# A change to a kernel

A Trainium2 kernel in Tile. Each change is traced through the code before it is run; then its result is given, and at the end why.

## The inputs

From the reference program:

~~~python
D_MODEL = 2048
BATCH = 1
SEQ = 256
DEPTH = 2
GRID_W = 64
CTX_LEN = 256
MIX = D_MODEL
N_MIXERS = 4
BR = MIX // N_MIXERS
S5_GSIZE = 16
S5_GROUPS = BR // S5_GSIZE
S5_STATE = 64
HY_ORDER = 2
HY_EMB = 33
HY_BANDS = (HY_EMB - 1) // 2
HY_FFN = 64
HY_SHORT = 3
HY_FAST_DECAY = 0.3
HY_SLOW_DECAY = 1.5
HY_TARGET = 1e-2
RET_HEADS = 4
RET_DK = BR // RET_HEADS
RET_DV = BR // RET_HEADS
RET_CHUNK = 128
GLA_HEADS = 4
GLA_KW = BR // 2
GLA_DK = GLA_KW // GLA_HEADS
GLA_DV = BR // GLA_HEADS
GLA_LR = 16
GLA_TAU = 16.0
GLA_CHUNK = 64
ROPE_BASE = 10000.0
EPS = 1e-6
SEGMENTS = (
    ('s5_u', BR), ('s5_g', BR),
    ('hy_x', 3 * BR), ('hy_g', BR),
    ('ret_q', RET_HEADS * RET_DK), ('ret_k', RET_HEADS * RET_DK), ('ret_v', BR), ('ret_g', BR),
    ('gla_q', GLA_KW), ('gla_k', GLA_KW), ('gla_v', BR), ('gla_lr', 2 * GLA_LR), ('gla_g', BR),
)
SEG_NAMES = tuple(name for name, _ in SEGMENTS)
IN_W = sum(size for _, size in SEGMENTS)
F32 = jnp.float32
~~~

The reference program's inputs, by name, type and shape:

~~~text
x: float32 [1, 256, 2048]
c: float32 [1, 2048]
ctx: float32 [1, 256, 2048]
c_ctx: float32 [2048]
norm_w: float32 [2, 2048]
ada_w: float32 [2, 2048, 6144]
ada_b: float32 [2, 6144]
w_in: float32 [2, 2048, 6688]
w_out: float32 [2, 2048, 2048]
s5_a_re: float32 [2, 2, 32, 64]
s5_a_im: float32 [2, 2, 32, 64]
s5_log_dt: float32 [2, 2, 32]
s5_b_re: float32 [2, 2, 32, 64, 16]
s5_b_im: float32 [2, 2, 32, 64, 16]
s5_c_re: float32 [2, 2, 32, 16, 64]
s5_c_im: float32 [2, 2, 32, 16, 64]
s5_d: float32 [2, 512]
s5_glu_w: float32 [2, 512, 512]
s5_glu_b: float32 [2, 512]
hy_conv_w: float32 [2, 3, 1536]
hy_conv_b: float32 [2, 1536]
hy_w1: float32 [2, 33, 64]
hy_b1: float32 [2, 64]
hy_f1: float32 [2, 64]
hy_w2: float32 [2, 64, 64]
hy_b2: float32 [2, 64]
hy_f2: float32 [2, 64]
hy_w3: float32 [2, 64, 64]
hy_b3: float32 [2, 64]
hy_f3: float32 [2, 64]
hy_w4: float32 [2, 64, 2048]
hy_bias: float32 [2, 2, 512]
ret_norm_w: float32 [2, 512]
gla_gate_w: float32 [2, 2, 16, 256]
gla_gate_b: float32 [2, 2, 256]
gla_norm_w: float32 [2, 512]
final_norm_w: float32 [2048]
~~~

## The kernel

This version passes the check below. Parts that the changes do not touch are left out, as marked.

~~~python
import math
from contextlib import ExitStack
import numpy as np
import concourse.bass as bass
import concourse.tile as tile
from concourse import mybir
from concourse._compat import with_exitstack
F32 = mybir.dt.float32
F32R = mybir.dt.float32r
I32 = mybir.dt.int32
AF = mybir.ActivationFunctionType
OP = mybir.AluOpType
PSUM = bass.MemoryType.PSUM
DRAM = bass.MemoryType.DRAM
D = 2048
KT = D // 128
IN_W = 6688
LC = 256
T = 512
OFF = {'s5_u': 0, 's5_g': 512, 'hy_x': 1024, 'hy_g': 2560, 'ret_q': 3072, 'ret_k': 3584, 'ret_v': 4096,
       'ret_g': 4608, 'gla_q': 5120, 'gla_k': 5376, 'gla_v': 5632, 'gla_lr': 6144, 'gla_g': 6176}
EPS = 1e-6
MAGIC = 12582912.0
# ... lines 24 to 28 left out
PI = float(np.nextafter(np.float32(math.pi), np.float32(0)))
def constants():
    f8 = np.float64
    c = {}
    c['ident'] = np.eye(128)
    c['ones'] = np.ones((128, 128))
    m = np.arange(256, dtype=f8)
    w = 2 * np.pi * (m + 0.5) / 512
# ... lines 37 to 59 left out
    for h in range(4):
        g = 1.0 - 2.0 ** (-5.0 - h)
        d = s[None, :] - s[:, None]
        ll = g ** np.abs(d) + (d == 0)
        cl = g ** (256 + d) + g ** (256 - d)
        rm[h, 0] = ll.reshape(2, 128, 256).transpose(1, 0, 2)
        rm[h, 1] = cl.reshape(2, 128, 256).transpose(1, 0, 2)
    c['rmask'] = rm * 128 ** -0.5
    inv = 10000.0 ** (-np.arange(32, dtype=f8) / 32)
    pos = np.arange(256)
    al = np.concatenate([(pos // 64)[:, None] * inv, (pos % 64)[:, None] * inv], axis=-1)
    ac = pos[:, None] * (10000.0 ** (-np.arange(64, dtype=f8) / 64))
    ang = np.concatenate([ac, al], 0).T
    c['rope'] = np.stack([np.concatenate([np.cos(ang)] * 2, 0), np.concatenate([-np.sin(ang), np.sin(ang)], 0)], 1)
    sm = np.ones((128, 512))
    sm[:, ::64] = 0
    c['smask'] = sm
    s64 = np.arange(64)
    gm = np.stack([s64[:, None] <= s64[None, :], s64[:, None] >= s64[None, :]], 1)
    c['qidx'] = np.broadcast_to(np.arange(64, dtype=f8), (128, 64))
    md = np.zeros((128, 16))
    for q in range(4):
        md[q * 32:q * 32 + 16] = np.eye(16)
    c['mdiag'] = md
    c = {k: np.ascontiguousarray(v, dtype=np.float32) for k, v in c.items()}
    c['gmask'] = np.ascontiguousarray(np.concatenate([gm, gm], 0).astype(np.int32))
    return c
STAGES = (0, 1, 2, 4, 6, 8)
GRP, GRP0 = 4, 2
MARK = lambda label: None
LAST = ['']
def mark(label):
    LAST[0] = label
    MARK(label)
class Net:
    def __init__(self, ctx, tc, I, C):
        self.tc, self.nc, self.I, self.C = tc, tc.nc, I, C
        nc = tc.nc
        self.kp = ctx.enter_context(tc.tile_pool(name="kp", bufs=1))
        self.sm = ctx.enter_context(tc.tile_pool(name="sm", bufs=2))
        self.tp = ctx.enter_context(tc.tile_pool(name="tp", bufs=2))
        self.ps = ctx.enter_context(tc.tile_pool(name="ps", bufs=4, space=PSUM))
        self.dr = ctx.enter_context(tc.tile_pool(name="dr", bufs=2, space=DRAM))
        self.wp = ctx.enter_context(tc.tile_pool(name="wp", bufs=4))
        self.hp = ctx.enter_context(tc.tile_pool(name="hp", bufs=32))
        kp = self.kp
        self.K = {}
        for k in ('ident', 'ones', 'qidx', 'mdiag', 'gmask'):
            a = C[k]
            t = kp.tile(list(a.shape), I32 if k == 'gmask' else F32, name="c_" + k)
            nc.scalar.dma_start(t, a)
            self.K[k] = t
        self.eps = kp.tile([128, 1], F32, name="eps")
        nc.vector.memset(self.eps, EPS)
        self.hpi = kp.tile([128, 1], F32, name="hpi")
        nc.vector.memset(self.hpi, math.pi / 2)
        self.bg = iter(())
        self.cur = 'A'
    def t2(self):
        return self.tp.tile([128, 512], F32, name="m" + self.cur, tag="m" + self.cur, bufs=NM[self.cur])
    def trt(self):
        return self.tp.tile([128, 512], F32, name="tr", tag="tr", bufs=NTR)
    def hs(self, dt=F32R):
        return self.hp.tile([128, 512], dt, name="hs", tag="hs", bufs=32)
    def const2(self, ap):
        t = self.t2()
        n = 1
        for d in ap.shape[1:]:
            n *= d
        v = t[:ap.shape[0], :n]
        if len(ap.shape) > 2:
            ap = ap.rearrange("p a b -> p (a b)")
        self.nc.scalar.dma_start(v, ap)
        return v
    def pm(self):
        return self.ps.tile([128, 512], F32, name="p" + self.cur, tag="p" + self.cur, bufs=2)
    def pj(self):
        return self.ps.tile([128, 512], F32, name="pj", tag="pj", bufs=3)
    def cp(self, out, in_, eng='s'):
        if eng == 's':
            self.nc.scalar.copy(out, in_)
        elif eng == 'v':
            self.nc.vector.tensor_copy(out, in_)
        else:
            self.nc.gpsimd.tensor_copy(out, in_)
    def tt(self, out, a, b, op, eng='v'):
        (self.nc.vector if eng == 'v' else self.nc.gpsimd).tensor_tensor(out, a, b, op=op)
    def mul(self, out, a, b, eng='v'):
        self.tt(out, a, b, OP.mult, eng)
    def add(self, out, a, b, eng='v'):
        self.tt(out, a, b, OP.add, eng)
    def sub(self, out, a, b, eng='v'):
        self.tt(out, a, b, OP.subtract, eng)
    def stt(self, out, in0, scalar, in1, op0=OP.mult, op1=OP.add):
        self.nc.vector.scalar_tensor_tensor(out, in0, scalar, in1, op0=op0, op1=op1)
    def mm(self, out, lhsT, rhs, start=True, stop=True):
        self.nc.tensor.matmul(out, lhsT, rhs, start=start, stop=stop)
    def tr(self, out, in_):
        p = in_.shape[0]
        self.nc.tensor.transpose(out, in_, self.K['ident'][:p, :p])
    def reduce_2pi(self, r, x, n):
        nc = self.nc
        nc.vector.tensor_scalar(n, x, 1.0 / (2 * math.pi), MAGIC, op0=OP.mult, op1=OP.add)
        nc.vector.tensor_scalar(n, n, MAGIC, None, op0=OP.subtract)
        self.stt(r, n, -C1, x)
        self.stt(r, n, -C2, r)
        self.stt(r, n, -C3, r)
        nc.vector.tensor_scalar(r, r, PI, -PI, op0=OP.min, op1=OP.max)
    def exp_acc(self, out, x, n, r, ni):
        nc = self.nc
        nc.vector.tensor_scalar(out, x, -104.0, 89.0, op0=OP.max, op1=OP.min)
        x = out
        nc.vector.tensor_scalar(n, x, 1.0 / math.log(2.0), MAGIC, op0=OP.mult, op1=OP.add)
        nc.vector.tensor_scalar(n, n, MAGIC, -127.0, op0=OP.subtract, op1=OP.max)
        nc.vector.tensor_scalar(n, n, 128.0, None, op0=OP.min)
        self.stt(r, n, -L1, x)
        self.stt(r, n, -L2, r)
        nc.vector.tensor_scalar(out, r, 1.0 / 5040, None, op0=OP.mult)
        for k in (720, 120, 24, 6, 2, 1):
            self.stt(out, out, 1.0 / k, r, op0=OP.add, op1=OP.mult)
        nc.vector.tensor_scalar(n, n, 127.0, None, op0=OP.add)
        self.cp(ni, n, 'v')
        nc.vector.tensor_scalar(ni, ni, 23, None, op0=OP.logical_shift_left)
        self.stt(out, out, 1.0, ni.bitcast(F32), op0=OP.add, op1=OP.mult)
    def rsqrt_mean(self, r, ss, n, c0=0, g=1):
        r, ss = (x.rearrange("p (g c) -> p g c", g=g)[:, :, c0:] for x in (r, ss))
        self.nc.scalar.activation(r, ss, AF.Sqrt, bias=self.eps[:r.shape[0]], scale=1.0 / n)
        self.nc.vector.reciprocal(r, r)
    VEC = {'norm_w': (0, 16), 'glu_b': (16, 4), 'conv_w': (20, 36), 'conv_b': (56, 12), 'hy_bias': (68, 8),
           'ret_norm': (76, 4), 'gla_norm': (80, 4), 'gate_b': (84, 4)}
    def vectors(self, i):
        nc, I = self.nc, self.I
        rows = self.t2()[:, :128]
        src = {'norm_w': I['norm_w'][i], 'glu_b': I['s5_glu_b'][i], 'conv_w': I['hy_conv_w'][i].rearrange("a b -> (a b)"),
               'conv_b': I['hy_conv_b'][i], 'hy_bias': I['hy_bias'][i].rearrange("a b -> (a b)"),
               'ret_norm': I['ret_norm_w'][i], 'gla_norm': I['gla_norm_w'][i],
               'gate_b': I['gla_gate_b'][i].rearrange("a b -> (a b)")}
        for k, (o, n) in self.VEC.items():
            nc.scalar.dma_start(rows[o:o + n], src[k].rearrange("(n p) -> n p", p=128))
        p = self.pm()
        self.tr(p[:, :88], rows[:88])
        v = self.sm.tile([128, 88], F32, name="vec")
        self.cp(v, p[:, :88])
        return v
    def gla(self, i, v, qd, kd_, vd, lrs, lat_only, y_cb):
        mark(f'gla{i}')
        nc, K = self.nc, self.K
        pl = self.pm()
# ... lines 208 to 222 left out
        for ct in range(2):
# ... lines 224 to 227 left out
            for a in range(2):
                nc.sync.dma_start(vt[a].rearrange("p (t c) -> p t c", t=2),
                                  vd[a * 256:(a + 1) * 256, ct * 256:(ct + 1) * 256].rearrange("(t p) c -> p t c", p=128))
            vv = lambda t, h2: vt[t // 2][:, (t % 2) * 256 + h2 * 128:(t % 2) * 256 + (h2 + 1) * 128]
            QS, KS, QI, SLOT = {}, {}, {}, {}
            for d in range(2):
# ... lines 234 to 243 left out
                if d == 0:
                    nc.vector.tensor_tensor_scan(b, smask, m, initial=0.0, op0=OP.mult, op1=OP.add)
                else:
                    nc.vector.tensor_tensor_scan(b[:, ::-1], smask, m[:, ::-1], initial=0.0, op0=OP.mult, op1=OP.add)
                bv = b.rearrange("p (c t) -> p c t", t=64)
                ref, last = (31, 63) if d == 0 else (32, 0)
# ... lines 250 to 259 left out
                dec = self.sm.tile([128, 8], F32, name="dec")
# ... lines 261 to 271 left out
                S = [self.t2(), self.t2()]
# ... lines 273 to 291 left out
            ss = self.sm.tile([128, 8], F32, name="gss")
            o = {}
            for t in tts:
# ... lines 295 to 301 left out
                for h2 in range(2):
                    for d in range(2):
                        for c2 in range(2):
                            cs = slice(c2 * 64, (c2 + 1) * 64)
                            nc.vector.copy_predicated(bd[cs, d, h2, cs], K['gmask'][cs, d, :], pav[h2][cs, d, :])
                at = self.t2()
                atv = at[:, :256].rearrange("p (h t) -> p h t", h=2)
# ... lines 309 to 311 left out
                for h2 in range(2):
                    po = self.pm()
                    hs = slice(h2 * 64, (h2 + 1) * 64)
                    hc = slice(0, 128)
                    todo = [(c2, 2 * t + c2, d) for c2 in range(2) for d in range(2) if 2 * t + c2 in SLOT[d]]
                    self.mm(po[:, hc], atv[:, h2, :], vv(t, h2), start=True, stop=not todo)
                    for n, (c2, c, d) in enumerate(todo):
                        self.mm(po[c2 * 64:(c2 + 1) * 64, hc], QI[d][hs, c * 64:(c + 1) * 64], SLOT[d][c][hs],
                                start=False, stop=n == len(todo) - 1 or todo[n + 1][0] != c2)
                    o[t, h2] = oo[:, (t % 2) * 256 + h2 * 128:(t % 2) * 256 + (h2 + 1) * 128]
                    self.norm_part(po[:, hc], o[t, h2], ss[:, h2 * 4 + t:h2 * 4 + t + 1])
# ... lines 323 to 325 left out
    def norm_part(self, po, o, ss):
        j = self.sm.tile([128, 128], F32, name="junk")
        self.nc.scalar.activation(j, po, AF.Square, accum_out=ss)
        self.cp(o, po)
    def norm_out(self, o, r, lo, h, y_cb):
        p = self.pm()
        for n, x in enumerate(o):
            self.nc.vector.tensor_scalar(x, x, r[:, n:n + 1], None, op0=OP.mult)
            self.tr(p[:, lo + n * 128:lo + (n + 1) * 128], x)
        y_cb(h, p)
    def ret(self, qd, kd, vd, lat_only, y_cb):
        mark(f'ret{int(lat_only)}')
        nc = self.nc
        cosT, sinT = self.t2(), self.t2()
# ... lines 340 to 343 left out
        for h in range(4):
            qk = []
            for xd, lo in ((qd, lat), (kd, 0)):
# ... lines 347 to 352 left out
                self.add(x[:, lo:], x[:, lo:], sw[:, lo:])
                qk.append(x)
            q, k = qk
            vt = self.t2()
# ... lines 357 to 369 left out
            ss = self.sm.tile([128, 4], F32, name="rss")
            po = self.pm()
            for t in tts:
                src = [('cc', 0), ('cc', 1)] if t < 2 else [('cl', 0), ('cl', 1), ('ll', 0), ('ll', 1)]
                for n, (key, s) in enumerate(src):
                    s4 = s + (2 if key == 'll' else 0)
                    self.mm(po[:, t * 128:(t + 1) * 128], att[key][:, s * 256 + (t % 2) * 128:s * 256 + (t % 2 + 1) * 128],
# ... lines 377 to 389 left out
    def hy_filters(self, i):
        nc, I, K = self.nc, self.I, self.K
        mark(f'hyf{i}')
        sv = self.sm.tile([128, 6], F32, name="hyv", bufs=1)
# ... lines 394 to 418 left out
        nc, I, K = self.nc, self.I, self.K
# ... lines 420 to 471 left out
    def hy_conv(self, v, ct, p, lat_only):
        nc = self.nc
        wo, bo = self.VEC['conv_w'][0], self.VEC['conv_b'][0]
        w = [v[:, wo + j * 12 + ct:wo + j * 12 + ct + 1] for j in range(3)]
        x = self.trt()
        n = 256 if lat_only else 512
        nc.scalar.activation(x[:, :n], p[:, :n], AF.Identity, bias=v[:, bo + ct:bo + ct + 1], scale=w[1])
        xs, pv = (a[:, :n].rearrange("p (s t) -> p s t", t=256) for a in (x, p))
        self.stt(xs[:, :, 1:], pv[:, :, :-1], w[0], xs[:, :, 1:])
        self.stt(xs[:, :, :-1], pv[:, :, 1:], w[2], xs[:, :, :-1])
        return x
    def hyena(self, i, v, kfd, xd, lat_only, y_cb):
# ... lines 484 to 494 left out
        for o in range(2):
            for s in range(ns):
# ... lines 497 to 510 left out
                Y = {}
# ... lines 512 to 553 left out
    def cmul(self, orr, oi, ar, ai, br, bi, t1, t2, eng=('v', 'v')):
        e0, e1 = eng
        self.mul(orr, ar, br, e0)
        self.mul(t1, ai, bi, e0)
        self.sub(orr, orr, t1, e0)
        self.mul(oi, ar, bi, e1)
        self.mul(t2, ai, br, e1)
        self.add(oi, oi, t2, e1)
    def s5_params(self, i):
        mark(f's5par{i}')
        nc, I, K = self.nc, self.I, self.K
        P = {}
# ... lines 566 to 569 left out
        ld = self.sm.tile([32, 2], F32, name="s5ld", bufs=1)
# ... lines 571 to 576 left out
        sa, sb, sc = (self.t2().rearrange("p (k g) -> p k g", g=32) for _ in range(3))
        a_re, a_im, dt, lam, mag, th, r, n, sn, cs, den, t1, co_re, co_im, nr, t8 = (sa[:, k] for k in range(16))
        prm = self.sm.tile([128, 2, 32], F32, name="s5prm", bufs=1)
# ... lines 580 to 593 left out
        nc.scalar.activation(cs, t1, AF.Sin, scale=-1.0, bias=self.hpi)
        nc.vector.tensor_scalar(t1, r, 8.0, None, op0=OP.mult)
        self.reduce_2pi(ph, t1, n)
        pr, pi = sb[:, 0:9], sc[:, 0:9]
        nc.vector.memset(pr[:, 0], 1.0)
        nc.vector.memset(pi[:, 0], 0.0)
        self.mul(pr[:, 1], mag, cs)
        self.mul(pi[:, 1], mag, sn)
        for m in (1, 2, 4):
            b = lambda x: x[:, m:m + 1].to_broadcast([128, m, 32])
            ta, tc = sb[:, 9:9 + m], sc[:, 9:9 + m]
            self.cmul(pr[:, m + 1:2 * m + 1], pi[:, m + 1:2 * m + 1], pr[:, 1:m + 1], pi[:, 1:m + 1], b(pr), b(pi), ta, tc)
        nc.vector.tensor_scalar(nr, pr[:, 1], 1.0, None, op0=OP.subtract)
# ... lines 607 to 618 left out
        py, px = (self.t2().rearrange("p (r g t) -> p r g t", r=2, t=8) for _ in range(2))
        lo, hi = slice(0, 64), slice(64, 128)
        for ri, w in ((0, pr), (1, pi)):
            up = lambda h, s: w[h, s].rearrange("p t g -> p g t")
            self.cp(py[lo, ri], up(lo, slice(0, 8)), 'v')
            self.cp(py[hi, ri], up(hi, slice(7, None, -1)), 'v')
# ... lines 625 to 632 left out
        cbr = self.sm.tile([128, 33, 16], F32, name="cbr", bufs=1)
        cbi = self.sm.tile([128, 33, 16], F32, name="cbi", bufs=1)
        nc.vector.memset(cbr[:, 32], 0.0)
        nc.vector.memset(cbi[:, 32], 0.0)
        bc = lambda x: x[:, :, None].to_broadcast([128, 32, 16])
        g3 = lambda x: x.rearrange("p (g i) -> p g i", i=16)
        t3, t4 = self.t2(), self.t2()
        self.cmul(cbr[:, :32], cbi[:, :32], g3(braw[0]), g3(braw[1]), bc(co_re), bc(co_im), g3(t3), g3(t4))
        P['cb'] = (cbr, cbi)
        dq = self.sm.tile([128, 8], F32, name="s5d", bufs=1)
# ... lines 643 to 649 left out
        for k in ('s5_c_re', 's5_c_im'):
# ... lines 651 to 659 left out
            self.cp(y, p)
            P['c'].append(y.rearrange("p (g o) -> p g o", o=16))
        return P
    def s5_gen(self, i, P, hb):
        mark(f's5gen{i}')
        nc, K = self.nc, self.K
        g0 = hb * 4
        gs = slice(g0, g0 + 4)
        v4 = lambda x: x.rearrange("p (g o t) -> p g o t", g=4, o=16)
        bo = lambda x: x[:, gs, :, None].to_broadcast([128, 4, 16, 8])
        bt = lambda x: x[:, gs, None, :].to_broadcast([128, 4, 16, 8])
        ta, tb = self.t2(), self.t2()
        wr, wi, xr, xi = (self.t2() for _ in range(4))
# ... lines 673 to 702 left out
        self.add(kcv[:, 7], kcv[:, 7], pv[0][:, 0])
        self.stt(kcv[:, 7], K['mdiag'], P['dq'][:, hb:hb + 1], kcv[:, 7])
        kd = self.dr.tile([128, 240], F32, name="kd")
        nc.sync.dma_start(kd, kc[:, :240])
        M = self.t2()
        for q in range(4):
            src = bass.AP(tensor=kd.tensor, offset=kd.offset + q * 32 * 240, ap=[[240, 16], [16, 8], [1, 128]])
            nc.sync.dma_start(M[:, q * 128:(q + 1) * 128], src)
        Ws = []
        for x in (xr, xi):
# ... lines 713 to 716 left out
            self.cp(w, p)
            Ws.append(w)
        t1, snp, rho = (self.t2() for _ in range(3))
        ang, cs = t1[:, :256], t1[:, 256:]
        sn = snp[:, :256]
        v = lambda x: x.rearrange("p (g q) -> p g q", q=64)
        self.mul(v(ang), K['qidx'][:, None, :].to_broadcast([128, 4, 64]), P['ph'][:, gs, None].to_broadcast([128, 4, 64]), 'g')
        self.reduce_2pi(ang, ang, snp[:, 256:])
        nc.scalar.activation(sn, ang, AF.Sin)
        nc.scalar.activation(ang, ang, AF.Abs)
        nc.scalar.activation(cs, ang, AF.Sin, scale=-1.0, bias=self.hpi)
        nc.gpsimd.tensor_scalar(snp[:, 256:], sn, -1.0, 0.0, op0=OP.mult, op1=OP.add)
        rv = rho.rearrange("p (r g q) -> p r g q", r=2, q=64)
        for r in range(2):
# ... lines 731 to 733 left out
    def s5_run(self, u, G, lat_only, y):
        mark(f's5run{int(lat_only)}')
        nc = self.nc
        p = self.pm()
        for q in range(4):
            uq = u[:, q * 64:(q + 1) * 64]
            ur = uq.rearrange("p (s c) -> p s c", s=2)[:, :, ::-1]
            for ri in range(2):
# ... lines 742 to 744 left out
                self.mm(o[64:].rearrange("p (s c) -> p s c", s=2), w[:, 64:], ur)
        r2 = lambda x: x.rearrange("p (r f) -> p r f", r=2)
        csb = G['cs'][:, None, :].to_broadcast([128, 2, 256])
        snb = r2(G['snp'])
# ... lines 749 to 753 left out
        c = self.t2()
        nc.vector.tensor_tensor_scan(c, G['rho'], a, initial=0.0, op0=OP.mult, op1=OP.add)
        self.mul(r2(a), r2(c), csb)
        self.mul(r2(b), r2(c)[:, ::-1], snb, 'g')
# ... lines 758 to 766 left out
        py = self.pm()
# ... lines 768 to 783 left out
    def s5_store_u(self, ud):
        def f(ct, p):
            x = self.trt()
            self.cp(x.rearrange("p (t q) -> p t q", t=8)[:, ::-1], p.rearrange("p (q t) -> p t q", t=8))
            self.nc.sync.dma_start(ud[ct * 8:(ct + 1) * 8].rearrange("g (i t) q -> (g i) (t q)", t=8), x)
        return f
    def s5_mix(self, i, P, v, ud, lat_only, y_cb):
        nc, I = self.nc, self.I
        nq = 32 if lat_only else 64
        yd = self.dr.tile([32, 128, nq], F32, name=f"yd{i}", bufs=1)
        for b in range(4):
            U = self.t2()
            nc.sync.dma_start(U.rearrange("p (g q) -> p g q", g=8), ud[b * 8:(b + 1) * 8].rearrange("g p q -> p g q"))
            y = self.t2()
            for h in range(2):
                G = self.s5_gen(i, P, 2 * b + h)
                self.s5_run(U[:, h * 256:(h + 1) * 256], G, lat_only, y[:, h * 4 * nq:(h + 1) * 4 * nq])
            nc.sync.dma_start(yd[b * 8:(b + 1) * 8].rearrange("g p q -> p g q"), y[:, :8 * nq].rearrange("p (g q) -> p g q", g=8))
        mark(f's5glu{i}')
        g = []
        n = 8 * nq
        gb = self.VEC['glu_b'][0]
        for ct in range(4):
            y = self.t2()
            nc.sync.dma_start(y[:, :n], yd[ct * 8:(ct + 1) * 8].rearrange("g (o t) q -> (g o) (t q)", t=8))
            nc.scalar.activation(y[:, :n], y[:, :n], AF.Gelu_apprx_tanh)
            g.append(y)
        w = []
        for k in range(4):
            x = self.t2()
            nc.sync.dma_start(x, I['s5_glu_w'][i, k * 128:(k + 1) * 128])
            w.append(x)
        for ct in range(4):
            p = self.pm()
# ... lines 818 to 821 left out
            o = self.t2()
            tq = lambda x: x[:, :n].rearrange("p (t q) -> p t q", t=8)
            self.mul(o[:, :n].rearrange("p (q t) -> p t q", t=8), tq(g[ct]), tq(s))
            y_cb(ct, o)
    def s5_test(self, i, v, u_src, lat_only, wo):
        ud = self.dr.tile([32, 128, 64], F32, name="ud")
        for ct in range(4):
            x = u_src(ct)
            p = self.pm()
            self.nc.vector.tensor_copy(p, x)
            self.s5_store_u(ud)(ct, p)
        def cb(ct, o):
            p = self.pm()
            lo = 256 if lat_only else 0
            self.cp(p[:, lo:], o[:, :512 - lo])
            wo(ct, p)
        P = self.s5_params(i)
        self.s5_mix(i, P, v, ud, lat_only, cb)
    def split(self, hi, lo, x):
        self.nc.scalar.copy(hi, x)
        self.nc.vector.tensor_tensor(lo, x, hi.bitcast(F32), op=OP.subtract)
    def raw(self):
        return self.wp.tile([128, 2, 272], F32, name="raw", tag="raw", bufs=NRAW)
    def whl(self, tag):
        return self.wp.tile([128, 2, 272], F32R, name=tag, tag=tag, bufs=NHL)
    def wpart(self, src, r0, c0, w, step=True):
        raw = self.raw()[:, :, :w]
        self.nc.sync.dma_start(raw, src[r0:r0 + 256, c0:c0 + w].rearrange("(k p) c -> p k c", p=128))
        hi, lo = self.whl('whi')[:, :, :w], self.whl('wlo')[:, :, :w]
        self.split(hi, lo, raw)
        if step:
            self.step()
        return hi, lo
    def step(self, n=1):
        lab = LAST[0]
        for _ in range(n):
            next(self.bg, None)
        mark(lab)
    def proj_part(self, W, kq, c0, ps, t0, first, last, step=True):
        hi, lo = self.wpart(W, kq * 256, c0, 256, step)
        for j in range(2):
            cs = slice(j * 128, (j + 1) * 128)
            o = ps[j][:, t0:]
            for k in range(2):
                xh, xl = self.hh[kq * 2 + k][:, t0:], self.hl[kq * 2 + k][:, t0:]
                self.mm(o, hi[:, k, cs], xh, start=first and k == 0, stop=False)
                self.mm(o, hi[:, k, cs], xl, start=False, stop=False)
                self.mm(o, lo[:, k, cs], xh, start=False, stop=last and k == 1)
    def proj_t(self, W, c0, ncol, t0, cb):
        mark(f'pt{int(t0 > 0)}@{c0}')
        for a in range(0, ncol, 256):
            ps = [self.pj(), self.pj()]
            for kq in range(8):
                self.proj_part(W, kq, c0 + a, ps, t0, kq == 0, kq == 7)
            for j in range(2):
                cb(a // 128 + j, ps[j])
    def proj_n(self, W, c0, w, toks, cb, banks=None, order=range(8), step=True):
        mark(f'pn{len(toks)}@{c0}')
        per = 512 // w
        banks = [b() for b in banks or [self.pj] * (-(-len(toks) // per))]
        for nq, kq in enumerate(order):
            hi, lo = self.wpart(W, kq * 256, c0, w, step)
            for n, t in enumerate(toks):
                tk = slice(t * 128, (t + 1) * 128)
                o = banks[n // per][:, n % per * w:(n % per + 1) * w]
                for k in range(2):
                    kk = kq * 2 + k
                    mm = lambda a, b, start, stop: self.nc.tensor.matmul(o, a, b, start=start, stop=stop, skip_group_check=per > 1)
                    mm(self.hh[kk][:, tk], hi[:, k], nq == 0 and k == 0 and n % per == 0, False)
                    mm(self.hh[kk][:, tk], lo[:, k], False, False)
                    mm(self.hl[kk][:, tk], hi[:, k], False, nq == 7 and k == 1)
        for n, t in enumerate(toks):
            cb(t, banks[n // per][:, n % per * w:(n % per + 1) * w])
    def silu_c(self):
        nc = self.nc
        sc = self.kp.tile([128, KT, 32], F32, name="sc")
        nc.vector.memset(sc, 0.0)
        c2 = self.kp.tile([128, 2, KT], F32, name="c2")
        nc.sync.dma_start(c2[:, 0], self.I['c'].rearrange("b (p k) -> p (b k)", k=KT))
        nc.sync.dma_start(c2[:, 1], self.I['c_ctx'].rearrange("(p k) -> p k", k=KT))
        nc.scalar.activation(sc[:, :, 0:2], c2.rearrange("p v k -> p k v"), AF.Silu)
        self.sc = sc
    def ada(self, i, cols, n, group, done):
        nc = self.nc
        w = n // 2
        p = self.ps.tile([128, 512], F32, name="pa", tag="pa", bufs=1)[:, :w]
        src = self.I['ada_w'][i].rearrange("(p k) c -> p k c", k=KT)
        wl = min(n, 512)
        nk = 512 // wl
        loads = [(k, s, a) for k in range(0, KT, nk) for s in range(2) for a in range(0, n, wl)]
        todo = []
        for m, (k, s, a) in enumerate(loads):
            mark(f'ada{i}')
            x = self.raw().rearrange("p a b -> p (a b)")[:, :512].rearrange("p (k c) -> p k c", k=nk)
            nc.sync.dma_start(x, src[:, k:k + nk, cols[s] + a:cols[s] + a + wl])
            for dk in range(nk):
                for b in range(0, wl, w):
                    todo.append((2 * s + (a + b) // w, k + dk, x[:, dk, b:b + w]))
            if (m + 1) % group == 0:
                for j, kk, xx in todo:
                    self.mm(p[j * 32:(j + 1) * 32], self.sc[:, kk], xx, start=kk == 0, stop=kk == KT - 1)
                todo = []
            if m < len(loads) - 1:
                yield
        r = self.sm.tile([128, 512], F32, name="adr", bufs=1)[:, :w]
        self.cp(r, p)
        done(r)
        yield
    def ada_cols(self, r, adab, k0, m):
        n = r.shape[1] // 128
        p = self.ps.tile([128, 512], F32, name="pa", tag="pa", bufs=1)
        for s in range(n):
            self.tr(p[:, s * 128:(s + 1) * 128], r[:, s * 128:(s + 1) * 128])
        pv = p[:, :n * 128].rearrange("p (s j w) -> p j s w", s=n, w=32)
        for sec in range(2):
            b = adab[:, sec * 16 + k0:sec * 16 + k0 + 2 * n].rearrange("p (j s) -> p j s", s=n)[:, :, :, None].to_broadcast([128, 2, n, 2])
            mv = m[:, sec, k0:k0 + 2 * n].rearrange("p (j s) v -> p j s v", s=n)
            self.add(mv, pv[:, 2 * sec:2 * sec + 2, :, 0:2], b)
    def ada_feat(self, i, f0, n, m, adab, group=GRP):
        return self.ada(i, (f0, 2048 + f0), n, group, lambda r: self.ada_cols(r, adab, f0 // 128, m))
    def ada_gate(self, i):
        def done(r):
            self.nc.sync.dma_start(self.gd[i], r)
        return self.ada(i, (4096, 5120), 1024, GRP, done)
    def gate_row(self, i, v, j):
        nc = self.nc
        x, b = self.t2(), self.t2()
        nc.sync.dma_start(x, self.gd[i][j * 32 + v].partition_broadcast(128))
        nc.sync.dma_start(b, self.I['ada_b'][i, 4096 + j * 512:4096 + (j + 1) * 512].partition_broadcast(128))
        self.add(x, x, b, 'g')
        return x
    def adab_cols(self, i):
        rows = self.t2()[:48, :128]
        self.nc.scalar.dma_start(rows, self.I['ada_b'][i].rearrange("(n p) -> n p", p=128))
        p = self.pm()
        self.tr(p[:, :48], rows)
        b = self.sm.tile([128, 48], F32, name="adab")
        self.cp(b, p[:, :48], 'v')
        return b
    def sumsq(self, ss, n, x):
        j = self.trt()[:, :x.shape[1]]
        self.nc.scalar.activation(j, x, AF.Square, accum_out=ss[:, n:n + 1])
    def rstd(self, ss):
        nt = ss.shape[1]
        s = self.sm.tile([128, 4], F32, name="xs1")[:, :nt]
        self.nc.vector.reduce_sum(s, ss, axis=mybir.AxisListType.X)
        r = self.sm.tile([128, 4], F32, name="xrs")[:, :nt]
        self.rsqrt_mean(r, s, D)
        return r
    def rrow(self, rs):
        p = self.pm()
        for t in range(4):
            d = self.sm.tile([128, 128], F32, name="junk")
            self.nc.vector.tensor_scalar(d, self.K['ident'], rs[:, t:t + 1], None, op0=OP.mult)
            self.mm(p[:, t * 128:(t + 1) * 128], self.K['ones'], d)
        x = self.t2()
        self.cp(x, p)
        return x
    def warm_sqrt(self, ss):
        j = self.sm.tile([128, 1], F32, name="warm")
        self.nc.scalar.activation(j, ss[:, 0, 0:1], AF.Sqrt, bias=self.eps, scale=1.0 / D)
    def make_h(self, k, x, m, vec, rrow):
        mark('makeh')
        nc = self.nc
        a = self.sm.tile([128, 2], F32, name="acol", bufs=4)
        self.stt(a, m[:, 1, k], 1.0, vec[:, k:k + 1].to_broadcast([128, 2]), op0=OP.add, op1=OP.mult)
        f = self.trt()
        halves = ((1, slice(0, 256)), (0, slice(256, 512)))
        for v, ts in halves:
            self.stt(f[:, ts], x[:, ts], a[:, v:v + 1], rrow[:, ts], op0=OP.mult, op1=OP.mult)
        hi, lo = self.hs(), self.hs()
        for v, ts in halves:
            b = m[:, 0, k, v:v + 1]
            nc.scalar.activation(hi[:, ts], f[:, ts], AF.Identity, bias=b)
            self.stt(lo[:, ts], f[:, ts], b, hi[:, ts].bitcast(F32), op0=OP.add, op1=OP.subtract)
        self.hh.append(hi)
        self.hl.append(lo)
    def y_put(self, lat):
        lo = 256 if lat else 0
        self.ys = self.dr.tile([16, 128, 512], F32, name="ys")
        def put(k, x):
            self.nc.sync.dma_start(self.ys[k, :, :512 - lo], x[:, :512 - lo])
        def y_from_psum(base):
            def f(h, p):
                x = self.t2()
                self.cp(x[:, lo:], p[:, lo:])
                put(base + h, x[:, lo:])
            return f
        return put, y_from_psum
    def spill(self, dst, t0, scale=None):
        def f(j, p):
            x = self.trt()
            if scale:
                self.nc.scalar.mul(x[:, t0:], p[:, t0:], scale)
            else:
                self.cp(x[:, t0:], p[:, t0:])
            self.nc.sync.dma_start(dst[j * 128:(j + 1) * 128, t0:], x[:, t0:])
        return f
    def spill_n(self, dst, c0, w):
        def f(t, p):
            x = self.trt()
            self.cp(x[:, :w], p[:, :w])
            self.nc.sync.dma_start(dst[t * 128:(t + 1) * 128, c0:c0 + w], x[:, :w])
        return f
    def dram(self, name, a, b):
        return self.dr.tile([a, b], F32, name=name)
    def qk_units(self, lat):
        lo = 256 if lat else 0
        self.ud, self.gq, self.gk = self.dr.tile([32, 128, 64], F32, name="ud"), self.dram("gq", 256, 512), self.dram("gk", 256, 512)
        self.rq, self.rk = self.dram("rq", 512, 512), self.dram("rk", 512, 512)
        return [('s5_u', 512, 0, self.s5_store_u(self.ud)), ('gla_q', 256, lo, self.spill(self.gq, lo, 0.125)),
                ('gla_k', 256, 0, self.spill(self.gk, 0)), ('ret_q', 512, lo, self.spill(self.rq, lo)),
                ('ret_k', 512, 0, self.spill(self.rk, 0))]
    def layer0_qk(self, xT, m, adab, vec, rrow, between):
        W = self.I['w_in'][0]
        units = [(OFF[n] + a, a // 128, cb) for n, w, _, cb in self.qk_units(False) for a in range(0, w, 256)]
        part = {}
        bounds = STAGES
        stage = lambda f: self.ada_feat(0, bounds[f] * 256, (bounds[f + 1] - bounds[f]) * 256, m, adab, 1 if f == 0 else GRP0)
        for _ in stage(0):
            pass
        last = len(bounds) - 2
        for f in range(last + 1):
            kqs = range(bounds[f], bounds[f + 1])
# ... lines 1046 to 1048 left out
            if f < last:
                self.bg = stage(f + 1)
                steps = (bounds[f + 2] - bounds[f + 1]) * 16 // (len(units) * len(kqs))
            between(f)
            for n, (c0, j0, cb) in enumerate(units):
                bank = self.pj if n % 2 == 0 else self.pm
                self.cur = 'B'
                ps = [bank(), bank()]
                mark(f'qk{f}')
                for kq in kqs:
                    self.proj_part(W, kq, c0, ps, 0, kq == kqs[0], kq == kqs[-1], False)
                    self.step(steps)
                for j in range(2):
                    if f == 0:
                        part[n, j] = self.t2()
                        self.cp(part[n, j], ps[j])
                    else:
                        self.add(part[n, j], part[n, j], ps[j])
                    if f == last:
                        cb(j0 + j, part[n, j])
            for _ in self.bg:
                pass
    def layer(self, i, vec, P, kfd, before_gates):
        nc, I = self.nc, self.I
        lat = i == 1
        W = I['w_in'][i]
# ... lines 1075 to 1078 left out
        if lat:
            units = self.qk_units(lat)
            proj = lambda k: self.proj_t(W, OFF[units[k][0]], *units[k][1:])
            proj(0)
        self.cur = 'A'
# ... lines 1084 to 1089 left out
        def ev(t, p):
            x = self.trt()
            self.cp(x[:, :240], p[:, :240])
            nc.sync.dma_start(vd[t * 128:(t + 1) * 128, 272:], x[:, :240])
            x = self.sm.tile([128, 32], F32, name="lrn", bufs=4)
            self.cp(x, p[:, 240:272], 'v')
            lrs[t] = x
# ... lines 1097 to 1110 left out
        def hx(j, p):
            x = self.hy_conv(vec, j, p[:, lo:], lat)
            nc.sync.dma_start(xd[j * 128:(j + 1) * 128, :n], x[:, :n])
        self.proj_t(W, OFF['hy_x'], 1536, lo, hx)
        self.cur = 'B'
        self.hyena(i, vec, kfd, xd, lat, lambda ct, o: put(4 + ct, o))
        self.cur = 'A'
        before_gates()
        y = {}
        def gate(base, nv):
            def f(j, p):
                s = self.trt()
                nc.scalar.activation(s[:, :n], p[:, lo:], AF.Silu)
                o = y[base + j] = self.t2()
                o = o[:, :n]
                nc.sync.dma_start(o, self.ys[base + j, :, :n])
                if nv is None:
                    self.mul(o, o, s[:, :n])
                else:
                    c = self.VEC[nv][0] + j
                    self.stt(o, o, vec[:, c:c + 1], s[:, :n], op1=OP.mult)
            return f
        self.proj_t(W, OFF['s5_g'], 512, lo, gate(0, None))
        self.proj_t(W, OFF['gla_g'], 512, lo, gate(12, 'gla_norm'))
        self.proj_t(W, OFF['ret_g'], 512, lo, gate(8, 'ret_norm'))
        self.proj_t(W, OFF['hy_g'], 512, lo, gate(4, None))
        mark(f'ysplit{i}')
        self.hh, self.hl = [None] * 16, [None] * 16
        for k in (0, 1, 2, 3, 12, 13, 14, 15, 8, 9, 10, 11, 4, 5, 6, 7):
            hi, l_ = self.hs(), self.hs()
            self.split(hi[:, :n], l_[:, :n], y[k][:, :n])
            self.hh[k], self.hl[k] = hi, l_
    WKQ = (0, 1, 6, 7, 4, 5, 2, 3)
    def w_out(self, i, c, toks, t0, x, gt, ss, step=True):
        cs = slice(c % 2 * 256, (c % 2 + 1) * 256)
        mark(f'wout{i}')
        def res(t, p):
            xx = x(t, c // 2)[:, cs]
            j = self.trt()[:, :256]
            self.mul(j, p[:, :256], gt[1 if t + t0 < 2 else 0][:, cs])
            self.add(xx, xx, j, 'v' if c == 7 else 'g')
            self.sumsq(ss[:, t], c, xx)
        self.proj_n(self.I['w_out'][i], c * 256, 256, toks, res, order=self.WKQ, step=step)
    def run(self, out):
        nc, I, tc = self.nc, self.I, self.tc
        self.gd = [self.dr.tile([128, 512], F32, name=f"gd{i}", bufs=1) for i in range(2)]
        kfd = [self.dr.tile([2, 2, 2, 128, 512], F32, name=f"kfd{i}", bufs=1) for i in range(2)]
        x1d = self.dr.tile([256, 2048], F32, name="x1d", bufs=1)
        src = lambda t: I['ctx'][0, t * 128:(t + 1) * 128] if t < 2 else I['x'][0, (t - 2) * 128:(t - 1) * 128]
        self.silu_c()
        self.cur = 'B'
        rows = []
        for t in range(4):
            r = [self.t2() for _ in range(4)]
            for c in range(4):
                nc.sync.dma_start(r[c], src(t)[:, c * 512:(c + 1) * 512])
            rows.append(r)
        self.cur = 'A'
        vec = [self.vectors(0), self.vectors(1)]
        adab = [self.adab_cols(0), self.adab_cols(1)]
        m = [self.sm.tile([128, 2, 16, 2], F32, name=f"mod{i}", bufs=1) for i in range(2)]
        hk = self.hy_kf(0, kfd[0])
        ss = self.sm.tile([128, 4, 8], F32, name="xss")
        for t in range(4):
            for c in range(4):
                self.sumsq(ss[:, t], c, rows[t][c])
        rrow = self.rrow(self.rstd(ss[:, :, :4]))
        self.cur = 'B'
        xT = []
        for k in range(KT):
            p = self.pm()
            for t in range(4):
                self.tr(p[:, t * 128:(t + 1) * 128], rows[t][k // 4][:, (k % 4) * 128:(k % 4 + 1) * 128])
            x = self.hs(F32)
            self.cp(x, p, 's' if k % 2 else 'v')
            xT.append(x)
        self.hh, self.hl = [], []
        Ps = {}
        def between(f):
            self.cur = 'A'
            if f == 1:
                for _ in hk:
                    pass
            if f == 1:
                Ps[0] = self.s5_params(0)
        self.layer0_qk(xT, m[0], adab[0], vec[0], rrow, between)
        def background():
            yield from self.ada_gate(0)
            for q in range(4):
                yield from self.ada_feat(1, q * 512, 512, m[1], adab[1])
            yield from self.ada_gate(1)
        self.bg = background()
        nxt = {}
        self.layer(0, vec[0], Ps[0], kfd[0], lambda: nxt.update({v: self.gate_row(0, v, 0) for v in (1, 0)}))
        x1, xT = {}, []
        def x0(t, c):
            if (t, c) not in x1:
                cur, self.cur = self.cur, 'B'
                x1[t, c] = self.t2()
                self.cur = cur
                nc.sync.dma_start(x1[t, c], src(t)[:, c * 512:(c + 1) * 512])
            return x1[t, c]
        ss = self.sm.tile([128, 4, 8], F32, name="xss")
        for c in range(8):
            self.cur = 'A'
            if c % 2 == 0:
                gt, nxt = nxt, {v: self.gate_row(0, v, c // 2 + 1) for v in (1, 0)} if c < 6 else None
            if c == 6:
                self.warm_sqrt(ss)
            self.w_out(0, c, range(4), 0, x0, gt, ss, c < 6)
            if c % 2:
                for t in (2, 3):
                    nc.sync.dma_start(x1d[(t - 2) * 128:(t - 1) * 128, c // 2 * 512:(c // 2 + 1) * 512], x1[t, c // 2])
            self.cur = 'B'
            for k in (2 * c, 2 * c + 1):
# ... lines 1226 to 1229 left out
                self.cp(x, p, 's' if k % 2 else 'v')
                xT.append(x)
            self.cur = 'A'
            if c == 0:
# ... lines 1234 to 1239 left out
        self.hh, self.hl = [], []
        for k in range(KT):
            self.make_h(k, xT[k], m[1], vec[1], rrow)
        nxt = {}
        self.layer(1, vec[1], Ps[1], kfd[1], lambda: nxt.update({0: self.gate_row(1, 0, 0)}))
        x2 = {}
        def xl(t, c):
            if (t, c) not in x2:
                cur, self.cur = self.cur, 'B'
                x2[t, c] = self.t2()
                self.cur = cur
                nc.sync.dma_start(x2[t, c], x1d[t * 128:(t + 1) * 128, c * 512:(c + 1) * 512])
            return x2[t, c]
        ss = self.sm.tile([128, 2, 8], F32, name="xs2")
        for c in range(8):
            if c == 6:
                self.warm_sqrt(ss)
            if c % 2 == 0:
                gt, nxt = nxt, {0: self.gate_row(1, 0, c // 2 + 1)} if c < 6 else None
                fw = self.t2()
                nc.scalar.dma_start(fw, I['final_norm_w'][c // 2 * 512:(c // 2 + 1) * 512].partition_broadcast(128))
            self.w_out(1, c, range(2), 2, xl, gt, ss)
            cs = slice(c % 2 * 256, (c % 2 + 1) * 256)
            for t in range(2):
                xx = x2[t, c // 2][:, cs]
                self.mul(xx, xx, fw[:, cs], 'v' if c == 7 else 'g')
        mark('final')
        rs = self.rstd(ss)
        for t in range(2):
            for c in range(4):
                x, r = x2[t, c], rs[:, t:t + 1]
                if c == 2:
                    nc.scalar.mul(x, x, r)
                else:
                    nc.vector.tensor_scalar(x, x, r, None, op0=OP.mult)
                (nc.sync if c % 2 else nc.scalar).dma_start(out[0, t * 128:(t + 1) * 128, c * 512:(c + 1) * 512], x)
@with_exitstack
def tile_kernel(ctx: ExitStack, tc: tile.TileContext, I, C, out):
    N = Net(ctx, tc, I, C)
    N.run(out)
NM = {'A': 16, 'B': 20}
NTR, NRAW, NHL = 5, 9, 6
def kernel(**inputs):
    import concourse.bacc as _bacc
    from concourse.bass_utils import run_bass_kernel_spmd as _run
    nc = _bacc.Bacc("TRN2", target_bir_lowering=False, num_devices=1)
    arrays, I, C = {}, {}, {}
    for pre, src, dst in (("in_", inputs, I), ("const_", constants(), C)):
        for name, a in src.items():
            a = np.ascontiguousarray(a)
            arrays[f"{pre}{name}_dram"] = a
            dst[name] = nc.dram_tensor(f"{pre}{name}_dram", a.shape, mybir.dt.from_np(a.dtype), kind="ExternalInput").ap()
    out = nc.dram_tensor("out_0_dram", (1, 256, D), F32, kind="ExternalOutput").ap()
    with tile.TileContext(nc, schedule_with_timeline_sim=True) as tc:
        tile_kernel(tc, I, C, out)
    r = _run(nc, [arrays], core_ids=[0])
    return r.results[0]["out_0_dram"]
~~~

## The check

Each version is built for the chip and then run in the instruction-level simulator with its race detector on. The run must end, and the outputs must be finite and agree with the reference within bounds. A version can fail by a data race, a semaphore race, a deadlock, NaN or inf, wrong values, a read of memory that it has not written, or a refusal by the build. The simulator fills memory that was never written with NaN and refuses most reads of bytes that still belong to an earlier tile. Tile gives a tile its slot at its first write; tiles of one tag take their slots in the order in which the code first writes them, while other ready work may be reordered; a deadlock over slots is found when the kernel is built. The race detector takes semaphore waits and drains, with what follows from them, as order. Queue order serves between TensorE's matmuls and transposes, except in the row-tile case below; on another engine it does not order a compute instruction's write after an earlier compute instruction's read, whatever the distance. It also counts as data races, when nothing orders them, two engines on one PSUM bank and 32-partition quadrant, reads included; two matmuls from different row tiles of one tiling mode into one bank and quadrant; and two Pool instructions in which different Q7 cores both read or both write the same 16 partitions, the cores being counted from each operand's start partition. A wait on an engine's compute instruction covers its earlier compute instructions. Most reads of SBUF or PSUM bytes last written under another tensor's name are refused, padding included.

## Change 1, to the kernel above

~~~diff
--- before.py
+++ after.py
@@ -81,6 +81,7 @@
     for q in range(4):
         md[q * 32:q * 32 + 16] = np.eye(16)
     c['mdiag'] = md
+    c['ones1'] = np.broadcast_to(np.eye(2, 32), (128, 2, 32))
     c = {k: np.ascontiguousarray(v, dtype=np.float32) for k, v in c.items()}
     c['gmask'] = np.ascontiguousarray(np.concatenate([gm, gm], 0).astype(np.int32))
     return c
@@ -101,10 +102,11 @@
         self.ps = ctx.enter_context(tc.tile_pool(name="ps", bufs=4, space=PSUM))
         self.dr = ctx.enter_context(tc.tile_pool(name="dr", bufs=2, space=DRAM))
         self.wp = ctx.enter_context(tc.tile_pool(name="wp", bufs=4))
+        self.acp = ctx.enter_context(tc.tile_pool(name="acp", bufs=4))
         self.hp = ctx.enter_context(tc.tile_pool(name="hp", bufs=32))
         kp = self.kp
         self.K = {}
-        for k in ('ident', 'ones', 'qidx', 'mdiag', 'gmask'):
+        for k in ('ident', 'ones', 'qidx', 'mdiag', 'gmask', 'ones1'):
             a = C[k]
             t = kp.tile(list(a.shape), I32 if k == 'gmask' else F32, name="c_" + k)
             nc.scalar.dma_start(t, a)
@@ -939,14 +941,57 @@
             self.add(mv, pv[:, 2 * sec:2 * sec + 2, :, 0:2], b)
     def ada_feat(self, i, f0, n, m, adab, group=GRP):
         return self.ada(i, (f0, 2048 + f0), n, group, lambda r: self.ada_cols(r, adab, f0 // 128, m))
+    def ada_el(self, i, cols, nv, done):
+        nc = self.nc
+        src = self.I['ada_w'][i].rearrange("(p k) c -> p k c", k=KT)
+        acc = {(s, v): self.acp.tile([128, 512], F32, name="acc", tag="acc", bufs=4) for s in range(2) for v in range(nv)}
+        todo = []
+        def take():
+            s, k, x = todo.pop(0)
+            mark(f'ada{i}')
+            for v in range(nv):
+                e = ELENG[v]
+                a, c = acc[s, v], self.sc[:, k, v:v + 1]
+                if k == 0:
+                    e(nc).tensor_scalar(a, x, c, 0.0, op0=OP.mult, op1=OP.add)
+                else:
+                    e(nc).scalar_tensor_tensor(a, x, c, a, op0=OP.mult, op1=OP.add)
+        for s in range(2):
+            for k in range(KT):
+                mark(f'ada{i}')
+                x = self.raw().rearrange("p a b -> p (a b)")[:, :512]
+                nc.sync.dma_start(x, src[:, k, cols[s]:cols[s] + 512])
+                todo.append((s, k, x))
+                if len(todo) > ELAG:
+                    take()
+                yield
+        while todo:
+            take()
+        p = self.ps.tile([128, 512], F32, name="pa", tag="pa", bufs=1)[:, :256]
+        for v in range(nv):
+            for s in range(2):
+                for a in range(2):
+                    j = 2 * s + a
+                    self.mm(p[j * 32:(j + 1) * 32], self.K['ones1'][:, v], acc[s, v][:, a * 256:(a + 1) * 256],
+                            start=v == 0, stop=v == nv - 1)
+        r = self.sm.tile([128, 512], F32, name="adr", bufs=1)[:, :256]
+        self.cp(r, p)
+        done(r)
+        yield
+    def ada_feat_el(self, i, f0, m, adab):
+        return self.ada_el(i, (f0, 2048 + f0), 2, lambda r: self.ada_cols(r, adab, f0 // 128, m))
     def ada_gate(self, i):
-        def done(r):
-            self.nc.sync.dma_start(self.gd[i], r)
-        return self.ada(i, (4096, 5120), 1024, GRP, done)
+        def done(a):
+            def f(r):
+                self.nc.sync.dma_start(self.gd[i][:, a], r)
+            return f
+        for a in range(2):
+            yield from self.ada_el(i, (4096 + a * 1024, 4608 + a * 1024), 2 - i, done(a))
     def gate_row(self, i, v, j):
         nc = self.nc
         x, b = self.t2(), self.t2()
-        nc.sync.dma_start(x, self.gd[i][j * 32 + v].partition_broadcast(128))
+        for b_ in range(2):
+            nc.sync.dma_start(x[:, b_ * 256:(b_ + 1) * 256], self.gd[i][(2 * (j % 2) + b_) * 32 + v, j // 2].partition_broadcast(128))
         nc.sync.dma_start(b, self.I['ada_b'][i, 4096 + j * 512:4096 + (j + 1) * 512].partition_broadcast(128))
         self.add(x, x, b, 'g')
         return x
@@ -1153,7 +1198,7 @@
         self.proj_n(self.I['w_out'][i], c * 256, 256, toks, res, order=self.WKQ, step=step)
     def run(self, out):
         nc, I, tc = self.nc, self.I, self.tc
-        self.gd = [self.dr.tile([128, 512], F32, name=f"gd{i}", bufs=1) for i in range(2)]
+        self.gd = [self.dr.tile([128, 2, 256], F32, name=f"gd{i}", bufs=1) for i in range(2)]
         kfd = [self.dr.tile([2, 2, 2, 128, 512], F32, name=f"kfd{i}", bufs=1) for i in range(2)]
         x1d = self.dr.tile([256, 2048], F32, name="x1d", bufs=1)
         src = lambda t: I['ctx'][0, t * 128:(t + 1) * 128] if t < 2 else I['x'][0, (t - 2) * 128:(t - 1) * 128]
@@ -1197,7 +1242,7 @@
         def background():
             yield from self.ada_gate(0)
             for q in range(4):
-                yield from self.ada_feat(1, q * 512, 512, m[1], adab[1])
+                yield from self.ada_feat_el(1, q * 512, m[1], adab[1])
             yield from self.ada_gate(1)
         self.bg = background()
         nxt = {}
@@ -1278,7 +1323,9 @@
     N = Net(ctx, tc, I, C)
     N.run(out)
 NM = {'A': 16, 'B': 20}
-NTR, NRAW, NHL = 5, 9, 6
+NTR, NRAW, NHL = 5, 7, 5
+ELENG = (lambda nc: nc.vector, lambda nc: nc.vector)
+ELAG = 2
 def kernel(**inputs):
     import concourse.bacc as _bacc
     from concourse.bass_utils import run_bass_kernel_spmd as _run
~~~

### Trace

1. The hunks, in order.
   - `constants`: new `ones1`, [128,2,32], row v being `eye(2,32)[v]`.
   - `Net.__init__`: new pool `acp`; `ones1` joins the loaded constants in `kp`.
   - New `ada_el` and `ada_feat_el`: tag `acc` (4 × [128,512]), `raw` loads, VectorE accumulation, final matmuls into `pa`, then `adr`.
   - `ada_gate` runs two `ada_el`; `gate_row` reads `gd` in two halves.
   - `gd` becomes [128,2,256].
   - `background` uses `ada_feat_el` for layer 1.
   - `NRAW` 9→7, `NHL` 6→5, `ELENG`, `ELAG = 2`.

2. Is `ones1` correct as a stationary operand? `self.K['ones1'][:, v]` is [128,32] with ones in column v only. The product with `acc[s, v]` puts the partition sum in row v of the 32-row output and zeros in the others. The old form gave row v = Σ over p,k of `sc[p,k,v]*w[p*16+k,c]`. The new form sums k on VectorE and p on TensorE, under the same `(p k)` split. `sc` is written by `silu_c` before the generator runs, and `ones1` by its DMA. The values agree.

3. Do the PSUM flags hold? For nv=2, v=0 visits j=0,1,2,3 with start, and v=1 visits them again with start=False. The Trainium skill's PSUM page says `first_mm` clears the bank only over the quadrants written. Each j is its own quadrant, so j=1's start leaves j=0 alone. K is 128, so there is one row tile. For nv=1, start and stop coincide. All 128 partitions × 256 columns are written before `self.cp(r, p)`. `pa` then passes to `ada_cols` as before, with the first `pa` already read.

4. Are the vector instructions legal and initialised? At k=0 `tensor_scalar(a, x, c, 0.0)` writes all 512 columns; for k=1..15 `scalar_tensor_tensor(a, x, c, a)` updates the same addresses. The scalar is [128,1] fp32, and the tensors start at partition 0. Tile adds the semaphores for the chain. The four `acc` slots are first written in the order (0,0),(0,1),(1,0),(1,1). The next generator needs them after the matmuls, which are already in the code, so no slot cycle forms.

5. Can `raw` run out? A yield leaves at most two ada loads pending (len 3 triggers `take`). `wpart` uses one at a time and its readers follow at once. Seven slots leave five free, even across the two `w_out` calls that do not step. `whi`/`wlo` with five slots are consumed within each part. No deadlock appears.
   Space per partition: `acc` +8192 and `ones1` +256; `raw` −2×2176; `whi` and `wlo` −2176 each. Net: 8448 − 8704 = −256 bytes, so it shrinks.

6. Is the `gd` mapping right? Gate column block j=3 starts at 4096+1536=5632. In `ada_el` with a=1 the columns are (5120, 5632), so s=1, halves at quadrants 2 and 3. `gate_row` reads rows `(2*(3%2)+b_)*32+v` = 64+v and 96+v, index `3//2` = 1. Block j=0 reads rows v and 32+v, index 0. Layer 1 uses only v=0, which matches `2 - i` = 1. Correct.

7. How many `next` calls does each generator need? The old `ada` yields after each load but the last, then once after `done`. A 512-column feature run has 32 loads and thus 32 calls, with `done` in the 32nd. The old gate has 64 loads, 64 calls. The new `ada_el` yields after every one of 32 loads, and runs the tail, `done` and a final yield in the 33rd call. So `ada_gate(0)` takes 66 calls instead of 64, and four features take 132 instead of 128.
   `m[1]` is complete after 198 calls instead of 192.

8. Are 198 calls made before `m[1]` is read? One call is made per stepping `wpart`. In layer 0 the qk units ran in `layer0_qk` with the earlier `bg`. The remaining columns are:
   - `hy_x`: 1536/256 × 8 = 48.
   - Four gate projections: 4 × 2 × 8 = 64.
   - `ret_v` (512) and `gla_v`+`gla_lr` (544): calls left out. `ev` handles a 272-wide part (`p[:, 240:272]` being lr), so 2×272 and 2×256 are likely, giving 4 × 8 = 32.
   - `w_out(0, c, ..., c < 6)` steps for c=0..5: 6 × 8 = 48; c=6 and 7 make none.

   The total is 144 + 48 = 192, exactly the old need. The first gate still closes: about 80 calls precede `before_gates`, against 66.

9. Following the sixth run: five `ada_el` use 165 calls, leaving 27 for q=3. Its calls 1 to 27 issue loads s=0 k=0..15 and s=1 k=0..10. Its `done`, which calls `ada_cols` with f0//128 = 12, has not run. So `mv = m[:, sec, 12:16]` is not written when the code reaches `for k in range(KT): self.make_h(k, xT[k], m[1], vec[1], rrow)`. At k=12 `make_h` reads `m[:, 1, 12]` in its first `stt`. Does any printed line drain `bg` there? `for _ in self.bg: pass` stands only in `layer0_qk`, before `background()` is assigned. The remaining six calls arrive in `layer(1)`, after the reads. Tile orders by the traced code, so the write follows the read. Lines 1234 to 1239, and those of `gla`, `ret` and `hyena`, are left out; an unseen `step` there could cover six calls, but none is printed.

10. Does that read hit another tile's bytes? `mod1` has its own name with bufs=1, and q=0..2 already wrote part of it. Columns 12..15 were never written, so they hold the NaN fill. The root is a read before any write.

11. Weighing: layout, flags, slots and space close. The call count does not: 198 are needed and 192 are found on the printed lines, with the old version fitting exactly. This fault would be certain on every schedule, since it is set in code order. The forecast is a read of never-written `m[1]` columns in `make_h` at k=12, possibly reported as NaN. The remaining doubt is the left-out lines that might step the background.

Verdict before the run: it reads memory that it has not written, or goes out of bounds (chance of passing: 23 in 100).

### Result

The version read memory that it had not written, or went out of bounds.

~~~text
RuntimeError: Attempt to read data for sbuf tensor mod1_176 (id: 41) accessed memory that's uninitialized
~~~

## Trying a fix

Step 9 found this fault, on step 7's count: `mod1_176` is `m[1]`, whose name is `mod{i}`, and 41 is only its tensor id. A repair must give every `ada_el` run 32 calls again; its load loop serves features and gates alike.

~~~diff
--- before.py
+++ after.py
@@ -965,5 +965,6 @@
                 if len(todo) > ELAG:
                     take()
-                yield
+                if s == 0 or k < KT - 1:
+                    yield
         while todo:
             take()
~~~

Skipping the yield after the last load puts the tail and `done` in call 32. The gate and four features then take 64 + 128 = 192 calls, exactly what the passing kernel needed, so `m[1]` is complete before `make_h`. No space or slot count changes. The remaining risk is a second fault behind the first, in the new `acc` chain, the `pa` matmuls or the `gd` halves; their flags and mapping traced clean, so passing is likely. Chance of passing: 88 in 100.

The patched version passed the check.

The run confirms that 32 calls per `ada_el` run cure the fault; the patched version was not run on a chip. Nothing of the change is lost, only the call between the last load and its use. "A repair must give every `ada_el` run 32 calls" is false: six further calls or a drain before `make_h` would do, and `ada_gate(1)` comes after that read. By step 8's partly guessed count, no call is spare; a drain there would help.

## Why change 1 failed

Tile orders only what is traced, in code order, so a generator's write protects a later read only if enough calls come before that read. The old `ada` protected it with `if m < len(loads) - 1:`, which put `done` in the call of the last load; no printed drain did. On a chip the columns would hold whatever SBUF held, so layer 1 would be wrong: harm by the code, not run.

The trace in hindsight. The forecast was right, and for the true cause. Steps 7 to 9 decided it, and their arithmetic holds when recounted. Step 8 rested on left-out lines for 32 of the calls, and said "likely". Step 11's "192 are found on the printed lines" is therefore false: the printed lines give 160, and the other 32 are inferred. The result settles the doubt left in step 9: no unseen `step` or drain covered the shortfall. It also bears out step 10, where the root was a read before any write. The patched version, at 192 calls, agrees with that count, though a pass does not prove the exact number of calls made.

To carry over. When background work is advanced by a fixed number of `next` calls, recount the calls up to its last write whenever its yields change, and compare them with the calls made before the first read, above all where nothing drains the generator.
